# Transformer block: gated delta rule, differential attention, and routed mixture of experts

A Trainium2 kernel in raw Bass, and a series of changes to it. Each change is traced through the code, then its result is given.

The kernel runs one block over 256 tokens of width 1024: input projections, a chunked delta-rule path, an attention path with a relative position bias, and 32 routed experts taken four per token. Each engine has its own instruction stream, and the Pool, ScalarE, DVE and PE streams all walk one Python list, `sched`, so that they agree on the order of stages. The PE writes the PSUM tensor `pb`, whose regions psA and psB are counted full in s_psA and s_psB and counted free in s_psAf and s_psBf. The expert part is a nested run-time loop, nr rounds by 32 experts: the PE gathers rows, forms the up and down products and combines them, while the DVE and the ScalarE clamp, activate and copy out of PSUM. Only explicit semaphores order the engines, and most loop waits compare a semaphore with the trip number k = r * E + e.

## The inputs

The reference program's inputs, by name, type and shape:

~~~text
x: float32 [1, 256, 1024]
g_mix: float32 [1, 1024]
w_in: float32 [1, 1024, 9232]
b_gate: float32 [1, 2, 1024]
conv_w: float32 [1, 4, 3072]
a_log: float32 [1, 8]
dt_bias: float32 [1, 8]
g_delta_out: float32 [1, 128]
q_norm: float32 [1, 64]
k_norm: float32 [1, 64]
lambda_q1: float32 [1, 64]
lambda_k1: float32 [1, 64]
lambda_q2: float32 [1, 64]
lambda_k2: float32 [1, 64]
g_subln: float32 [1, 128]
rel_bias: float32 [32, 8]
w_o: float32 [1, 1024, 1024]
g_ffn: float32 [1, 1024]
w_router: float32 [1, 1024, 32]
b_router: float32 [1, 32]
w_up: float32 [1, 32, 1024, 2048]
b_up: float32 [1, 32, 2048]
w_down: float32 [1, 32, 1024, 1024]
b_down: float32 [1, 32, 1024]
~~~

## The kernel

This version passes the check below. Parts that the changes do not touch are left out, as marked.

~~~python
import math
from contextlib import ExitStack
import concourse.bass as bass
import numpy as np
from concourse import mybir
F32 = mybir.dt.float32
BF16 = mybir.dt.bfloat16
I32 = mybir.dt.int32
U32 = mybir.dt.uint32
ALU = mybir.AluOpType
ACT = mybir.ActivationFunctionType
AX_X = mybir.AxisListType.X
P = 128
EPS = 1e-6
LAM_INIT = 0.8 - 0.6 * math.exp(-0.3 * 0)
LIMIT = 7.0
ALPHA = 1.702
MAX_DISTANCE = 128
TOP_K = 4
SLOTS = 64
FUTURE = -1e30
def bucket_ranges(n_buckets, seq):
    exact = n_buckets // 2
    n = np.arange(seq)
    nf = np.maximum(n, 1).astype(np.float32)
    far = exact + (np.log(nf / exact) / math.log(MAX_DISTANCE / exact) * (n_buckets - exact)).astype(np.int32)
    b = np.where(n < exact, n, np.minimum(far, n_buckets - 1))
    return [(int(n[b == i].min()), int(n[b == i].max())) for i in range(n_buckets)]
def block_kernel(nc, x, g_mix, w_in, b_gate, conv_w, a_log, dt_bias, g_delta_out, q_norm, k_norm,
                 lambda_q1, lambda_k1, lambda_q2, lambda_k2, g_subln, rel_bias, w_o, g_ffn,
                 w_router, b_router, w_up, b_up, w_down, b_down, out):
    _, T, D = x.shape
    NB = T // P
    KC = D // P
    H = D // P
    E = w_router.shape[2]
    F = w_down.shape[2]
    NBUCK = rel_bias.shape[0]
    assert NB == 2 and KC == 8 and F == D and E == 32
    C_Q, C_K, C_V, C_Z, C_BA = 0, D, 2 * D, 3 * D, 4 * D
    C_QD = 4 * D + 2 * H
    C_KD, C_VD, C_GA, C_GB = C_QD + D, C_QD + 2 * D, C_QD + 3 * D, C_QD + 4 * D
    GROUPS = [("k", C_K), ("q", C_Q), ("v", C_V), ("qd", C_QD), ("kd", C_KD), ("vd", C_VD),
              ("z", C_Z), ("ga", C_GA), ("gb", C_GB)]
    NT = 8 * len(GROUPS)
    NPIECE = NT // 4
# ... lines 47 to 70 left out
        sched.append(g)
        if i < len(fill):
            sched += fill[i]
    for f in fill[len(gdn):]:
        sched += f
    late = [("tile", t) for t in range(48, 72)]
    for s_ in [("nd", 3, 0), ("nd", 3, 1)] + [("on", h) for h in range(H)] + [("nr", 4), ("nd", 4, 0), ("nd", 4, 1), ("t5",)]:
        sched.append(s_)
        if s_[0] != "on" or s_[1] % 3 == 2:
            sched.append(late.pop(0))
    for i, s_ in enumerate(attn):
        sched.append(s_)
        if i % 2 and late:
            sched.append(late.pop(0))
    sched += late + [("nr", 5), ("nd", 5, 0), ("nd", 5, 1)]
    half_no = {it: i for i, it in enumerate([i for i in sched if i[0] in ("tile", "vd")])}
    norm_no = {it: i for i, it in enumerate([i for i in sched if i[0] in ("nsum", "on")])}
    nr_no = {it: i + 1 for i, it in enumerate([i for i in sched if i[0] == "nr"])}
    MAPS = {0: 1, 1: 1, 2: 2, 3: 2, 4: 1, 5: 1}
    USES = {"gr": "A", "g1": "AB", "g2": "AB", "g2t": "A", "sq": "AB", "upd": "AB", "m1": "AB", "m2": "AB",
            "f1": "A", "f2": "A", "nd": "A", "t5": "AB"}
    O_USES = {("o1", 0): "A", ("o2", 0): "AB", ("o1", 1): "A", ("o2", 1): "B", ("o3", 1): "A"}
    nA, nB, a_, b_ = {}, {}, 0, 0
    for it in sched:
        use = USES.get(it[0]) or O_USES.get(it, "")
        if "A" in use:
            nA[it] = a_
# ... lines 98 to 101 left out
    GA, GB = nA[("o3", 1)] + 1, nB[("o2", 1)] + 1
    nds = [i for i in sched if i[0] == "nd"]
    ctx = ExitStack()
    with ctx:
        ctx.enter_context(nc.allow_non_contiguous_dma(reason="small parameter vectors"))
        def sb(name, shape, dt=F32):
            return ctx.enter_context(nc.sbuf_tensor(name, shape, dt))
        def sem(name):
            return ctx.enter_context(nc.semaphore(name))
# ... lines 111 to 117 left out
        dl = sb("dl", [P, H * P])
        qk = sb("qk", [P, NB, H, P])
        qdec = sb("qdec", [P, H, P])
        atq = sb("atq", [P, H, T])
        atk = sb("atk", [P, H, T])
        atv = sb("atv", [P, NB, D])
        consts = sb("consts", [P, 13, P])
        ident, ones, tri, tri_s, low_s, bd64, nbd16, m32, m64, m128, map0, map1, flip = (consts[:, i, :] for i in range(13))
        par_rows = sb("par_rows", [P, P])
        par = sb("par", [P, P])
        par2 = sb("par2", [P, 40])
        wba = sb("wba", [P, KC, 2 * H])
        sm = sb("sm", [P, 520])
        rowbuf = sb("rowbuf", [8, 416])
        xn = ra[:, :].rearrange("p (b d) -> p b d", b=NB)
        A_ = ra[:, 0:D].rearrange("p (h j) -> p h j", h=H)
        X_ = ra[:, D:2 * D].rearrange("p (h j) -> p h j", h=H)
# ... lines 135 to 137 left out
        S_, T_, AE, XE = mats[:, 4], mats[:, 5], mats[:, 6], mats[:, 7]
# ... lines 139 to 154 left out
        pb = ctx.enter_context(nc.psum_tensor("pb", [P, 8, 512], F32))
        def half(i):
            return pb[:, i % 2, 0:T]
# ... lines 158 to 168 left out
        r_dram = nc.dram_tensor("t5_rows", [8, 384], F32)
        def small(i, n=16):
            return sm[:, i:i + n]
# ... lines 172 to 195 left out
        def rs(g):
            return small(264 + 32 * g, 16 * MAPS[g])
# ... lines 198 to 208 left out
        GT = moe2[:, 1536:1792]
# ... lines 210 to 274 left out
        def w_piece(n):
            if n < NPIECE:
                c = GROUPS[n // 2][1] + 512 * (n % 2)
                return win[:, c:c + 512].rearrange("(k p) n -> p k n", p=P)
            return w_o[0][:, 512 * (n - NPIECE):512 * (n - NPIECE) + 512].rearrange("(k p) n -> p k n", p=P)
        def piece_at(n):
            s = 2 * places[n]
            return ring[:, s:s + 2, :].rearrange("p s (k n) -> p (s k) n", n=512)
        def piece_count(n):
            return 16 * places[:n + 1].count(places[n])
        @block.sync
        def _(sp):
            def slab(e, j):
                if j < 8:
                    src = w_up[0, e] if isinstance(e, int) else w_up[0, bass.ds(e, 1)].rearrange("a p n -> (a p) n")
                    return src[j * P:(j + 1) * P, :]
                src = w_down[0, e] if isinstance(e, int) else w_down[0, bass.ds(e, 1)].rearrange("a p n -> (a p) n")
                return src[(j - 8) * 2 * P:(j - 7) * 2 * P, :].rearrange("(c p) n -> p c n", p=P)
            def slot(j):
                return ring[:, j, :] if j < 8 else ring[:, j, :].rearrange("p (c n) -> p c n", c=2)
# ... lines 295 to 326 left out
        def _(pool):
            n = [0]
            def link(ins):
                n[0] += 1
                ins.then_inc(s_pool, 1)
                pool.wait_ge(s_pool, n[0])
# ... lines 333 to 342 left out
            for i, src in enumerate((q_norm, k_norm)):
                for m in range(2):
                    pool.dma_start(rows2[34 + i:35 + i, 64 * m:64 * m + 64], src[0:1, :]).then_inc(s_par, 16)
            pool.dma_start(dtb, dt_bias[0:1, :].to_broadcast([P, H])).then_inc(s_small, 16)
            pool.dma_start(alog, a_log[0:1, :].to_broadcast([P, H])).then_inc(s_small, 16)
            for i, src in enumerate((lambda_q1, lambda_k1, lambda_q2, lambda_k2)):
                pool.dma_start(lamrow[:, i, :], src[0:1, :].to_broadcast([P, 64])).then_inc(s_small, 16)
            pool.dma_start(rowbuf[:, 384:384 - 0 + 16], rel_bias.rearrange("b h -> h b")[:, 0:16]).then_inc(s_small, 16)
            pool.dma_start(rowbuf[:, 400:416], rel_bias.rearrange("b h -> h b")[:, 16:32]).then_inc(s_small, 16)
            pool.memset(flip, 0.0)
            for m in (ident, ones, tri, tri_s, low_s):
                pool.memset(m, 0.0 if m is ident else 1.0)
            pool.memset(map0[:, 0:64], 1.0)
            pool.memset(map0[:, 64:P], 0.0)
            pool.memset(map1[:, 0:64], 0.0)
            pool.memset(map1[:, 64:P], 1.0)
            link(pool.memset(m128, 1.0))
            pool.affine_select(out=ident, in_=ident, compare_op=ALU.not_equal, fill=1.0, base=0, pattern=[[-1, P]], channel_multiplier=1)
            pool.affine_select(out=flip, in_=flip, compare_op=ALU.not_equal, fill=1.0, base=1 - P, pattern=[[1, P]], channel_multiplier=1)
            pool.affine_select(out=tri, in_=tri, compare_op=ALU.is_ge, fill=0.0, base=0, pattern=[[1, P]], channel_multiplier=-1)
            pool.affine_select(out=tri_s, in_=tri_s, compare_op=ALU.is_gt, fill=0.0, base=0, pattern=[[1, P]], channel_multiplier=-1)
            pool.affine_select(out=low_s, in_=low_s, compare_op=ALU.is_gt, fill=0.0, base=0, pattern=[[-1, P]], channel_multiplier=1)
            for m, w in ((nbd16, 16), (m32, 32), (bd64, 64)):
                v = m.rearrange("p (b w) -> p b w", w=w)
                o = m128.rearrange("p (b w) -> p b w", w=w)
# ... lines 368 to 377 left out
            pool.sem_inc(s_const, 1)
            pool.wait_ge(s_small, 16 * 8)
            pool.memset(rowbuf[:, T:384], FUTURE)
            for i, (lo, hi) in enumerate(bucket_ranges(NBUCK, T)):
# ... lines 382 to 385 left out
            for it in sched:
                if it == ("on", 0):
                    pool.wait_ge(s_t5st, 16)
                    pool.wait_ge(s_psAf, GA)
                    for h in range(H):
                        pool.dma_start(bias5[:, h, :], bass.AP(r_dram, h * 384, [[1, P], [1, T]])).then_inc(s_t5, 16)
                if it[0] == "gr":
                    b = it[1]
                    pool.wait_ge(s_dex, 2 * b + 2)
                    pool.tensor_tensor(decl, decl, spread(low_s), ALU.mult).then_inc(s_dm, 1)
                    pool.tensor_tensor(qk[:, b], qk[:, b], spread(tri), ALU.mult).then_inc(s_dm, 1)
                if it[0] == "g1" and it[1] == 1:
                    pool.wait_ge(s_eg, 1)
                    pool.tensor_tensor(qdec[:, :, :], qdec[:, :, :], qT[:, :, P:T], ALU.mult).then_inc(s_qd, 1)
                if it[0] == "g2":
                    b = it[1]
                    pool.wait_ge(s_psAf, nA[it] + 1)
                    link(pool.tensor_tensor(Pm[0], X_, spread(nbd16), ALU.mult))
                    link(pool.tensor_tensor(Qm[0], A_, spread(nbd16), ALU.mult))
                    pool.tensor_tensor(S_, Pm[0], spread(ident), ALU.add)
                    pool.tensor_tensor(T_, Qm[0], spread(ident), ALU.add)
                    pool.tensor_tensor(AE, A_, spread(m32), ALU.mult)
                    pool.tensor_tensor(XE, X_, spread(m32), ALU.mult).then_inc(s_E, 1)
                if it[0] == "m1":
                    _, b, m = it
                    pool.wait_ge(s_psA, nA[it] + 1)
                    pool.wait_ge(s_psB, nB[it] + 1)
                    nxt = (m64, m128)[m]
                    pool.tensor_tensor(AE, A_, spread(nxt), ALU.mult)
# ... lines 415 to 421 left out
            pool.iota(iota_s, [[0, 2], [1, SLOTS]], base=0, channel_multiplier=0, allow_small_or_imprecise_dtypes=True)
            pool.iota(iota_e, [[1, E]], base=0, channel_multiplier=0, allow_small_or_imprecise_dtypes=True).then_inc(s_const, 1)
        @block.scalar
        def _(act_e):
            sc = nc.scalar
            def row_squares(dst):
                for b in range(NB):
                    sc.activation(dst[:, b, :], xt[:, b, :], ACT.Square, accum_out=ss[:, b:b + 1]).then_inc(s_ss, 1)
            act_e.wait_ge(s_x, 16)
            row_squares(xn)
            def root(i, a, of):
                act_e.wait_ge(s_var, i + 1)
                sc.activation(a, of, ACT.Sqrt).then_inc(s_root, 1)
            root(0, rr, rt2)
            act_e.wait_ge(s_small, 16 * 8)
            sc.activation(alog, alog, ACT.Exp).then_inc(s_bact, 1)
            act_e.wait_ge(s_lam, 1)
            sc.activation(lamv[:, 0:2], lamv[:, 0:2], ACT.Exp).then_inc(s_lam, 1)
            def take_tile(t):
                act_e.wait_ge(s_pj, half_no[("tile", t)] + 1)
                src = half(half_no[("tile", t)])
                if t < 24:
                    sc.copy(cT[:, t, :], src).then_inc(s_pjf, 1)
                    if t >= 1:
                        conv_sigmoid(t - 1)
                    if 2 <= t < 18:
                        square(("nsum", t - 2), cT[:, t - 2, :])
                elif t < 40:
                    if t == 24:
                        conv_sigmoid(23)
                    square(("nsum", t), src)
                    sc.copy((atq if t < 32 else atk)[:, t % 8, :], src).then_inc(s_pjf, 1)
                else:
                    h, g = t % 8, (t - 48) // 8
                    if g == 2:
                        if h == 0:
                            act_e.wait_ge(s_psB, GB)
                        sc.activation(gb_[:, h, :], src, ACT.Sigmoid, bias=bgb_c[:, h:h + 1]).then_inc(s_pjf, 1)
                        return
                    if g == 0 and h == 0:
                        act_e.wait_ge(s_psA, GA)
                    i = 8 * g + h
                    if i >= 2:
                        act_e.wait_ge(s_gate, i - 1)
                    if g == 0:
                        sc.activation(zb[:, i % 2, :], src, ACT.Sigmoid)
                        sc.copy(zg[:, h, :], src).then_inc(s_pjf, 1)
                    else:
                        sc.activation(zb[:, i % 2, :], src, ACT.Sigmoid, bias=bga_c[:, h:h + 1]).then_inc(s_pjf, 1)
            def conv_sigmoid(t):
                act_e.wait_ge(s_conv, t + 1)
                if t >= 2:
                    act_e.wait_ge(s_silu, t - 1)
                sc.activation(sg[t % 2], acc[t % 2], ACT.Sigmoid).then_inc(s_sig, 1)
            def square(key, src):
                i = norm_no[key]
                if key[0] == "nsum" and key[1] < 16:
                    act_e.wait_ge(s_silu, key[1] + 1)
                if i >= 2:
                    act_e.wait_ge(s_nmm, i - 1)
                sc.activation(sqb[:, i % 2, :], src, ACT.Square).then_inc(s_sq, 1)
            def takeA(it, dst, src=psA):
                act_e.wait_ge(s_psA, nA[it] + 1)
                sc.copy(dst, src).then_inc(s_psAf, 1)
            for it in sched:
                if it[0] == "tile":
                    take_tile(it[1])
                elif it[0] == "vd":
# ... lines 490 to 492 left out
                    act_e.wait_ge(s_silu, 24)
                    sc.copy(atv[:, b, 512 * hf:512 * hf + 512], pb[:, n % 2, :]).then_inc(s_pjf, 1)
                elif it[0] == "nr":
                    root(nr_no[it], rs(it[1]), rt[:, 0:16 * MAPS[it[1]]])
# ... lines 497 to 506 left out
                elif it[0] == "gr":
                    b = it[1]
                    if b == 1:
                        act_e.wait_ge(s_psA, nA[it] + 1)
                        sc.activation(qdec[:, :, :], psA, ACT.Exp).then_inc(s_eg, 1)
                    else:
# ... lines 513 to 529 left out
                elif it[0] == "on":
                    act_e.wait_ge(s_psAf, GA)
                    act_e.wait_ge(s_psBf, GB)
                    square(it, oT[:, it[1], :])
                elif it[0] == "a1":
# ... lines 535 to 542 left out
                elif it[0] == "a2":
                    h = it[1]
                    act_e.wait_ge(s_atr, h + 1)
                    if h >= 2:
                        act_e.wait_ge(s_od, h - 1)
                    sc.copy(aT[h % 2], pb[:, 6, 0:3 * P].rearrange("p (k q) -> p k q", k=3)).then_inc(s_aT, 1)
                elif it[0] == "a3":
                    h = it[1]
# ... lines 551 to 555 left out
                    sc.activation(sqb[:, h % 2, :], pb[:, 7, 0:T], ACT.Square)
                    sc.copy(atq[:, h, :], pb[:, 7, 0:T]).then_inc(s_ode, 1)
            act_e.wait_ge(s_x1, NB)
            row_squares(xn)
# ... lines 560 to 562 left out
                sc.activation(wtop[:, b, :], top8[:, b, 0:TOP_K], ACT.Exp, bias=t4[:, b:b + 1], accum_out=s4[:, b:b + 1]).then_inc(s_tex, 1)
            act_e.wait_ge(s_plan, 1)
            nr = act_e.value_load(nr_i[0:1, 0:1], min_val=1, max_val=T // SLOTS)
            with act_e.Fori(0, nr) as r:
                with act_e.Fori(0, E) as e:
                    n = r * E + e
                    act_e.wait_ge(s_glu, n + 1)
                    sc.activation(sgm, glu, ACT.Sigmoid, scale=ALPHA).then_inc(s_sgm, 1)
                    act_e.wait_ge(s_actr, n + 1)
                    sc.copy(moe2[:, 512:1024], pb[:, 3, :]).then_inc(s_actT, 1)
                    act_e.wait_ge(s_gtr, n + 1)
                    act_e.wait_ge(s_comb, n + 1)
                    sc.copy(GT, pb[:, 3, 0:T]).then_inc(s_GT, 1)
                    act_e.wait_ge(s_dn, n + 1)
                    sc.copy(ys, pb[:, 2, :]).then_inc(s_ys, 1)
        @block.vector
        def _(dve):
            v = nc.vector
            n = [0]
            def link(ins):
                n[0] += 1
                ins.then_inc(s_dve, 1)
                dve.wait_ge(s_dve, n[0])
            def roots(i, y, x_, inv):
                v.reciprocal(inv, x_).then_inc(s_var, 1)
                dve.wait_ge(s_root, i + 1)
                link(v.tensor_tensor(inv, y, y, ALU.mult))
                link(v.tensor_tensor(x_, x_, inv, ALU.mult))
                link(v.tensor_scalar(x_, x_, -0.5, 1.5, ALU.mult, ALU.add))
                link(v.tensor_tensor(y, y, x_, ALU.mult))
            def rows_normalised(i, count):
                dve.wait_ge(s_ss, count)
                link(v.tensor_scalar(ss, ss, 1.0 / D, EPS, ALU.mult, ALU.add))
                roots(i, rr, ss, rt2)
                for b in range(NB):
                    v.tensor_scalar(xn[:, b, :], xt[:, b, :], rr[:, b:b + 1], None, ALU.mult).then_inc(s_xn, 1)
            def transposes_taken(gain, count0):
                for i in range(4):
                    b, c0 = i // 2, 4 * (i % 2)
                    dve.wait_ge(s_tr, count0 + i + 1)
                    v.tensor_tensor(hT[:, c0:c0 + 4, b * P:(b + 1) * P], pb[:, 2 + i, :].rearrange("p (c t) -> p c t", c=4),
                                    gain[:, c0:c0 + 4, None].to_broadcast([P, 4, P]), ALU.mult).then_inc(s_hT, 1)
# ... lines 605 to 607 left out
            link(v.tensor_copy(par2[:, 0:36], pb[:, 6, 128:164]))
            v.tensor_scalar(par2[:, 32:33], par2[:, 32:33], math.sqrt(P), None, ALU.mult)
            v.tensor_scalar(par2[:, 33:34], par2[:, 33:34], math.sqrt(P) * (1.0 - LAM_INIT), None, ALU.mult)
            v.scalar_tensor_tensor(out=qn_c, in0=qn_c, scalar=math.sqrt(64), in1=kn_c, op0=ALU.mult, op1=ALU.mult).then_inc(s_parc, 1)
            dve.wait_ge(s_parc, 1)
            transposes_taken(gmix_c, 0)
            dve.wait_ge(s_small, 16 * 8)
            link(v.tensor_tensor(lamrow[:, 0, :], lamrow[:, 0, :], lamrow[:, 1, :], ALU.mult))
            link(v.tensor_tensor(lamrow[:, 2, :], lamrow[:, 2, :], lamrow[:, 3, :], ALU.mult))
            v.tensor_reduce(lamv[:, 0:1], lamrow[:, 0, :], AX_X, ALU.add)
            v.tensor_reduce(lamv[:, 1:2], lamrow[:, 2, :], AX_X, ALU.add).then_inc(s_lam, 1)
            dve.wait_ge(s_lam, 2)
            link(v.tensor_tensor(lamc[:, 0:1], lamv[:, 1:2], lamv[:, 0:1], ALU.subtract))
# ... lines 621 to 634 left out
            def silu(t):
                dve.wait_ge(s_sig, t + 1)
                v.tensor_tensor(cT[:, t, :], acc[t % 2], sg[t % 2], ALU.mult).then_inc(s_silu, 1)
            def takeA(it):
                dve.wait_ge(s_psA, nA[it] + 1)
            def takeB(it):
                dve.wait_ge(s_psB, nB[it] + 1)
            def per_head(dst, src, col, done):
                for h in range(H):
                    ins = v.tensor_scalar(dst[:, h], src[:, h], col[:, h:h + 1], None, ALU.mult)
                ins.then_inc(done, 1)
            for it in sched:
# ... lines 647 to 702 left out
                elif it[0] == "gr":
# ... lines 704 to 715 left out
                    if b:
                        dve.wait_ge(s_psAf, nA[("g1", 0)] + 1)
                    link(v.tensor_tensor(decl, psA, gc[:, b, :, None].to_broadcast([P, H, P]), ALU.subtract))
                    link(v.tensor_scalar(qk[:, b], decl, 0.0, None, ALU.min))
# ... lines 720 to 722 left out
                elif it[0] == "g1":
# ... lines 724 to 726 left out
                    for h in range(H):
                        ins = v.scalar_tensor_tensor(out=A_[:, h], in0=psA[:, h], scalar=beta[:, b, h:h + 1], in1=decl[:, h], op0=ALU.mult, op1=ALU.mult)
                    ins.then_inc(s_psAf, 1)
                    takeB(it)
                    v.tensor_tensor(qk[:, b], qk[:, b], psB, ALU.mult).then_inc(s_psBf, 1)
                elif it[0] == "g2":
                    b = it[1]
# ... lines 734 to 740 left out
                elif it[0] == "sq":
                    takeB(it)
                    v.tensor_copy(Qm[(it[2] + 1) % 2], psB).then_inc(s_psBf, 1)
                elif it[0] in ("upd", "m2"):
                    op = ALU.add if it[0] == "upd" else ALU.subtract
                    takeA(it)
                    takeB(it)
                    v.tensor_tensor(S_, S_, psA, op).then_inc(s_psAf, 1)
                    v.tensor_tensor(T_, T_, psB, op).then_inc(s_psBf, 1)
                elif it[0] == "m1":
                    takeB(it)
                    v.tensor_copy(Qm[0], psB).then_inc(s_psBf, 1)
                elif it[0] == "f2":
                    takeA(it)
                    v.tensor_tensor(S_, S_, psA, ALU.subtract).then_inc(s_psAf, 1)
                elif it == ("o2", 0):
                    takeB(it)
                    v.tensor_copy(oT[:, :, 0:P], psB).then_inc(s_psBf, 1)
                elif it == ("o2", 1):
                    takeB(it)
                    v.tensor_copy(VN1, psB).then_inc(s_psBf, 1)
                elif it == ("o3", 1):
                    takeA(it)
                    v.tensor_copy(oT[:, :, P:T], psA).then_inc(s_psAf, 1)
                elif it[0] == "t5":
                    takeA(it)
                    takeB(it)
                    v.tensor_copy(kn[:, 0:D], psA_f).then_inc(s_psAf, 1)
                    v.tensor_copy(kn[:, D:2 * D], psB_f).then_inc(s_psBf, 1)
                elif it[0] == "a1":
                    h = it[1]
                    dve.wait_ge(s_lg, h + 1)
                    if h == 0:
                        dve.wait_ge(s_psBf, nB[("t5",)] + 1)
                    if h >= 2:
                        dve.wait_ge(s_ex, h - 1)
                    b0 = 2 + 2 * (h % 2)
                    rq = rs(2).rearrange("p (b h m) -> p b h m", b=NB, m=2)
                    for m in range(2):
                        v.scalar_tensor_tensor(out=lgt[h % 2][:, m, 0:T], in0=pb[:, b0 + m, 0:T], scalar=rq[:, 1, h, m:m + 1], in1=bias5[:, h, :], op0=ALU.mult, op1=ALU.add)
# ... lines 781 to 799 left out
            dve.wait_ge(s_gate, 16)
            dve.wait_ge(s_psAf, nA[("nd", 5, 1)] + 1)
            for h in range(H):
                v.tensor_tensor(oT[:, h, :], oT[:, h, :], zg[:, h, :], ALU.mult)
# ... lines 804 to 851 left out
            def select(col):
                for b in range(NB):
                    ins = v.tensor_scalar(sel[:, b, :], iota_s[:, 0:SLOTS], posm[:, b, col], None, ALU.is_equal)
                ins.then_inc(s_sel, 1)
            def take_gathered():
                v.tensor_tensor(xg, pb[:, 3, :].rearrange("p (c s) -> p c s", c=8),
                                gffn_c[:, :, None].to_broadcast([P, KC, SLOTS]), ALU.mult).then_inc(s_xg, 1)
            dve.wait_ge(s_plan, 1)
            select(slice(0, 1))
            dve.wait_ge(s_gath, 1)
            take_gathered()
            nr = dve.value_load(nr_i[0:1, 0:1], min_val=1, max_val=T // SLOTS)
            with dve.Fori(0, nr) as r:
                with dve.Fori(0, E) as e:
                    k = r * E + e
                    dve.wait_ge(s_gath, k + 1)
                    select(bass.ds(k + 1, 1))
                    dve.wait_ge(s_gtr, k)
                    for b in range(NB):
                        ins = v.tensor_scalar(selg[:, b, :], iota_s, posm[:, b, bass.ds(k, 1)], gate4[:, b, bass.ds(k, 1)], ALU.is_equal, ALU.mult)
                    ins.then_inc(s_selg, 1)
                    dve.wait_ge(s_up, k + 1)
                    pairs = pb[:, 0:2, :].rearrange("p n (f two) -> p n f two", two=2)
                    g2, l2 = glu.rearrange("p (n f) -> p n f", n=2), lin.rearrange("p (n f) -> p n f", n=2)
                    v.tensor_scalar(g2, pairs[:, :, :, 0], LIMIT, None, ALU.min).then_inc(s_glu, 1)
                    v.tensor_scalar(l2, pairs[:, :, :, 1], LIMIT, -LIMIT, ALU.min, ALU.max).then_inc(s_lin, 1)
                    v.tensor_copy(selE[:, :], seleye[:, bass.ds(k + 1, 1)].to_broadcast([96, SLOTS])).then_inc(s_sele, 1)
                    dve.wait_ge(s_gath, k + 2)
                    take_gathered()
                    dve.wait_ge(s_sgm, k + 1)
                    v.tensor_tensor(sgm, sgm, glu, ALU.mult).then_inc(s_mdve, 1)
                    dve.wait_ge(s_mdve, k + 1)
                    dve.wait_ge(s_lin, k + 1)
                    dve.wait_ge(s_actr, k)
                    v.scalar_tensor_tensor(out=act, in0=lin, scalar=1.0, in1=sgm, op0=ALU.add, op1=ALU.mult).then_inc(s_actv, 1)
            dve.wait_ge(s_fin, 1)
            for b in range(NB):
                v.tensor_tensor(xt[:, b, :], xt[:, b, :], pb[:, 4 + 2 * b:6 + 2 * b, :].rearrange("p n j -> p (n j)"), ALU.add).then_inc(s_res, 1)
        @block.tensor
        def _(pe):
            mm = nc.tensor.matmul
            def transposes(count_ready):
                for i in range(4):
                    b, c0 = i // 2, 4 * (i % 2)
                    pe.wait_ge(s_xn, count_ready + b + 1)
                    for c in range(4):
                        ins = nc.tensor.transpose(pb[:, 2 + i, c * P:(c + 1) * P], xn[:, b, (c0 + c) * P:(c0 + c + 1) * P], ident)
                    ins.then_inc(s_tr, 1)
            pe.wait_ge(s_const, 1)
            pe.wait_ge(s_par, 16 * 21)
            nc.tensor.transpose(pb[:, 6, 0:96], par_rows[0:96, :], ident[0:96, 0:96])
            nc.tensor.transpose(pb[:, 6, 128:164], rn[0:36, 0:P], ident[0:36, 0:36]).then_inc(s_ptr, 1)
            transposes(0)
            pe.wait_ge(s_hT, 4)
            pe.wait_ge(s_parc, 1)
            def half_free(n):
                if n >= 2:
                    pe.wait_ge(s_pjf, n - 1)
            def startA(it):
                pe.wait_ge(s_psAf, nA[it])
            def startB(it):
                pe.wait_ge(s_psBf, nB[it])
            def heads(ps, lhs, rhs, start=True, stop=True):
                for h in range(H):
                    ins = mm(ps[:, h], lhs(h), rhs(h), start=start, stop=stop)
                return ins
            for it in sched:
# ... lines 919 to 1017 left out
                elif it[0] == "upd":
# ... lines 1019 to 1022 left out
                    heads(psA, lambda h: q[:, h], lambda h: S_[:, h]).then_inc(s_psA, 1)
                    heads(psB, lambda h: p[:, h], lambda h: T_[:, h]).then_inc(s_psB, 1)
                elif it[0] == "m1":
                    _, b, m = it
                    startA(it)
                    startB(it)
                    pe.wait_ge(s_E, 3 * b + m + 1)
                    heads(psA, lambda h: AE[:, h], lambda h: S_[:, h]).then_inc(s_psA, 1)
                    heads(psB, lambda h: XE[:, h], lambda h: T_[:, h]).then_inc(s_psB, 1)
                elif it[0] == "m2":
                    startA(it)
                    startB(it)
                    heads(psA, lambda h: T_[:, h], lambda h: Pm[0][:, h]).then_inc(s_psA, 1)
                    heads(psB, lambda h: S_[:, h], lambda h: Qm[0][:, h]).then_inc(s_psB, 1)
                elif it[0] == "f1":
                    startA(it)
                    pe.wait_ge(s_psBf, nB[("m2", it[1], 1)] + 1)
                    pe.wait_ge(s_E, 3 * it[1] + 3)
                    heads(psA, lambda h: AE[:, h], lambda h: S_[:, h]).then_inc(s_psA, 1)
                elif it[0] == "f2":
                    startA(it)
                    heads(psA, lambda h: T_[:, h], lambda h: Pm[0][:, h]).then_inc(s_psA, 1)
                elif it == ("o1", 0):
                    startA(it)
                    heads(psA, lambda h: S_[:, h], lambda h: vb[:, h]).then_inc(s_psA, 1)
                elif it == ("o2", 0):
                    startA(it)
                    startB(it)
                    heads(psA, lambda h: kend[:, h], lambda h: VN0[:, h]).then_inc(s_psA, 1)
                    heads(psB, lambda h: VN0[:, h], lambda h: qk[:, 0, h]).then_inc(s_psB, 1)
                elif it == ("o1", 1):
                    startA(it)
                    heads(psA, lambda h: nkbg[:, h], lambda h: S_[:, h]).then_inc(s_psA, 1)
                elif it == ("o2", 1):
                    startB(it)
                    pe.wait_ge(s_psAf, nA[("o1", 1)] + 1)
                    for h in range(H):
                        mm(psB[:, h], S_[:, h], vb[:, h], start=True, stop=False)
                        ins = mm(psB[:, h], WT[:, h], state[:, h], start=False, stop=True)
                    ins.then_inc(s_psB, 1)
                elif it == ("o3", 1):
                    startA(it)
                    pe.wait_ge(s_qd, 1)
                    pe.wait_ge(s_psBf, nB[("o2", 1)] + 1)
                    for h in range(H):
                        mm(psA[:, h], state[:, h], qdec[:, h], start=True, stop=False)
                        ins = mm(psA[:, h], VN1[:, h], qk[:, 1, h], start=False, stop=True)
                    ins.then_inc(s_psA, 1)
                elif it[0] == "t5":
                    startA(it)
                    startB(it)
                    pe.wait_ge(s_t5, 16 * H)
                    for i in range(4):
                        ins = mm(pb[:, 2 + i, :], flip, kn[:, 512 * i:512 * i + 512], start=True, stop=True)
                        if i % 2:
                            ins.then_inc((s_psA, s_psB)[i // 2], 1)
                elif it[0] == "a1":
                    h = it[1]
                    b0 = 2 + 2 * (h % 2)
                    if h == 0:
                        pe.wait_ge(s_psAf, nA[("t5",)] + 1)
                        pe.wait_ge(s_psBf, nB[("t5",)] + 1)
                    if h >= 2:
                        pe.wait_ge(s_nm, h - 1)
                    for m in range(2):
                        rows = slice(64 * m, 64 * m + 64)
                        mm(pb[:, b0 + m, 0:T], atq[rows, h, P:T], atk[rows, h, :], start=True, stop=True)
                        ins = mm(pb[:, b0 + m, T:T + P], atq[rows, h, 0:P], atk[rows, h, 0:P], start=True, stop=True)
# ... lines 1091 to 1099 left out
                elif it[0] == "a3":
# ... lines 1101 to 1109 left out
                    mm(pb[:, 7, P:T], val[1], aT[h % 2][:, 1], start=False, stop=True)
                    mm(pb[:, 7, 0:P], val[0], aT[h % 2][:, 2], start=True, stop=True).then_inc(s_od, 1)
                elif it[0] == "a4":
                    h = it[1]
# ... lines 1114 to 1141 left out
            mm(pb[:, 6, 128:160], ones, cho[:, 0, :], start=True, stop=False)
            mm(pb[:, 6, 128:160], ones, cho[:, 1, :], start=False, stop=True).then_inc(s_cs, 1)
            for b in range(NB):
                ins = nc.tensor.transpose(pb[0:E, 3, b * P:(b + 1) * P], gat[:, b, :], ident)
# ... lines 1146 to 1150 left out
            def gather():
                for c in range(KC):
                    for b in range(NB):
                        ins = mm(pb[:, 3, c * SLOTS:(c + 1) * SLOTS], xn[:, b, c * P:(c + 1) * P], sel[:, b, :], start=(b == 0), stop=(b == NB - 1))
                ins.then_inc(s_gath, 1)
            def combine():
                for b in range(NB):
                    for n in range(2):
                        rows = slice(64 * n, 64 * n + 64)
                        ins = mm(pb[:, 4 + 2 * b + n, :], GT[rows, b * P:(b + 1) * P], ys[rows, :], start=False, stop=True, skip_group_check=True)
                return ins
            pe.wait_ge(s_sel, 1)
            gather()
            nr = pe.value_load(nr_i[0:1, 0:1], min_val=1, max_val=T // SLOTS)
            with pe.Fori(0, nr) as r:
                with pe.Fori(0, E) as e:
                    k = r * E + e
                    pe.wait_ge(s_sele, k + 1)
                    pe.wait_ge(s_xg, k + 1)
                    pe.wait_ge(s_lin, k)
                    pe.wait_ge(s_glu, k)
                    for n in range(2):
                        for hf in range(2):
                            mm(pb[64 * hf:64 * hf + 64, n, :], selE[:, :], bup3[:, (2 * hf + n) * 512:(2 * hf + n + 1) * 512], start=True, stop=False, skip_group_check=True)
                    for c in range(KC):
                        pe.wait_ge(s_slab[c], k * 16 + 16)
                        for n in range(2):
                            for hf in range(2):
                                ins = mm(pb[64 * hf:64 * hf + 64, n, :], xg[:, c, :], ring[:, c, (2 * hf + n) * 512:(2 * hf + n + 1) * 512], start=False, stop=(c == KC - 1), skip_group_check=True)
                        if c < KC - 1:
                            ins.then_inc(s_sused, 1)
                        else:
                            ins.then_inc(s_up, 1)
                    pe.wait_ge(s_GT, k)
                    pe.wait_ge(s_ys, k)
                    combine().then_inc(s_comb, 1)
                    pe.wait_ge(s_up, k + 1)
                    pe.sem_inc(s_sused, 1)
                    pe.wait_ge(s_sel, k + 2)
                    gather()
                    pe.wait_ge(s_actv, k + 1)
                    pe.wait_ge(s_xg, k + 2)
                    for j in range(4):
                        ins = nc.tensor.transpose(pb[:, 3, j * P:(j + 1) * P], act[:, j * P:(j + 1) * P], ident)
                    ins.then_inc(s_actr, 1)
                    pe.wait_ge(s_selg, k + 1)
                    pe.wait_ge(s_actT, k + 1)
                    for b in range(NB):
                        ins = nc.tensor.transpose(pb[:, 3, b * P:(b + 1) * P], selg[:, b, :], ident)
                    ins.then_inc(s_gtr, 1)
                    for c in range(KC):
                        j, hf_in = c % 4, c // 4
# ... lines 1203 to 1205 left out
                            ins = mm(pb[64 * hf:64 * hf + 64, 2, :], actT[:, j, hf_in, :], ring[:, 8 + c // 2, (c % 2) * 1024 + hf * 512:(c % 2) * 1024 + hf * 512 + 512], start=(c == 0), stop=(c == KC - 1), skip_group_check=True)
                        if c % 2 == 1 and c < KC - 1:
                            ins.then_inc(s_sused, 1)
                    ins.then_inc(s_dn, 1)
                    pe.wait_ge(s_dn, k + 1)
                    pe.sem_inc(s_sused, 1)
                    pe.wait_ge(s_GT, k + 1)
            pe.wait_ge(s_ys, nr * E)
            combine().then_inc(s_fin, 1)
_INS = ["x", "g_mix", "w_in", "b_gate", "conv_w", "a_log", "dt_bias", "g_delta_out", "q_norm", "k_norm",
        "lambda_q1", "lambda_k1", "lambda_q2", "lambda_k2", "g_subln", "rel_bias", "w_o", "g_ffn",
        "w_router", "b_router", "w_up", "b_up", "w_down", "b_down"]
def kernel(**inputs):
    import concourse.bacc as bacc
# ... lines 1220 to 1222 left out
    for name in _INS:
        a = np.ascontiguousarray(inputs[name])
        arrays[f"in_{name}_dram"] = a
        args.append(nc.dram_tensor(f"in_{name}_dram", a.shape, mybir.dt.from_np(a.dtype), kind="ExternalInput").ap())
    o = nc.dram_tensor("out_dram", inputs["x"].shape, F32, kind="ExternalOutput").ap()
# ... lines 1228 to 1231 left out
~~~

## The check

Each version is built for the chip and then run in the instruction-level simulator with its race detector on. The run must end, and the outputs must be finite and agree with the reference within bounds. A version can fail by a data race (a PSUM bank conflict among them), a semaphore race, a deadlock, NaN or inf, wrong values, a read of memory that it has not written, or a refusal by the build. The simulator fills memory that was never written with NaN and refuses most reads of bytes that still belong to an earlier tile.

## Change 1, to the kernel above

~~~diff
--- before.py
+++ after.py
@@ -566,11 +566,11 @@
             with act_e.Fori(0, nr) as r:
                 with act_e.Fori(0, E) as e:
                     n = r * E + e
-                    act_e.wait_ge(s_glu, n + 1)
+                    act_e.wait_ge(s_glu, n + 2)
                     sc.activation(sgm, glu, ACT.Sigmoid, scale=ALPHA).then_inc(s_sgm, 1)
-                    act_e.wait_ge(s_actr, n + 1)
+                    act_e.wait_ge(s_actr, n + 2)
                     sc.copy(moe2[:, 512:1024], pb[:, 3, :]).then_inc(s_actT, 1)
-                    act_e.wait_ge(s_gtr, n + 1)
+                    act_e.wait_ge(s_gtr, n + 2)
                     act_e.wait_ge(s_comb, n + 1)
                     sc.copy(GT, pb[:, 3, 0:T]).then_inc(s_GT, 1)
                     act_e.wait_ge(s_dn, n + 1)
@@ -857,6 +857,8 @@
                 v.tensor_tensor(xg, pb[:, 3, :].rearrange("p (c s) -> p c s", c=8),
                                 gffn_c[:, :, None].to_broadcast([P, KC, SLOTS]), ALU.mult).then_inc(s_xg, 1)
             dve.wait_ge(s_plan, 1)
+            for s_ in (s_GT, s_ys, s_glu, s_lin):
+                dve.sem_inc(s_, 1)
             select(slice(0, 1))
             dve.wait_ge(s_gath, 1)
             take_gathered()
@@ -866,7 +868,7 @@
                     k = r * E + e
                     dve.wait_ge(s_gath, k + 1)
                     select(bass.ds(k + 1, 1))
-                    dve.wait_ge(s_gtr, k)
+                    dve.wait_ge(s_gtr, k + 1)
                     for b in range(NB):
                         ins = v.tensor_scalar(selg[:, b, :], iota_s, posm[:, b, bass.ds(k, 1)], gate4[:, b, bass.ds(k, 1)], ALU.is_equal, ALU.mult)
                     ins.then_inc(s_selg, 1)
@@ -881,8 +883,8 @@
                     dve.wait_ge(s_sgm, k + 1)
                     v.tensor_tensor(sgm, sgm, glu, ALU.mult).then_inc(s_mdve, 1)
                     dve.wait_ge(s_mdve, k + 1)
-                    dve.wait_ge(s_lin, k + 1)
-                    dve.wait_ge(s_actr, k)
+                    dve.wait_ge(s_lin, k + 2)
+                    dve.wait_ge(s_actr, k + 1)
                     v.scalar_tensor_tensor(out=act, in0=lin, scalar=1.0, in1=sgm, op0=ALU.add, op1=ALU.mult).then_inc(s_actv, 1)
             dve.wait_ge(s_fin, 1)
             for b in range(NB):
@@ -1161,14 +1163,16 @@
                 return ins
             pe.wait_ge(s_sel, 1)
             gather()
+            pe.sem_inc(s_gtr, 1)
+            pe.sem_inc(s_actr, 1)
             nr = pe.value_load(nr_i[0:1, 0:1], min_val=1, max_val=T // SLOTS)
             with pe.Fori(0, nr) as r:
                 with pe.Fori(0, E) as e:
                     k = r * E + e
                     pe.wait_ge(s_sele, k + 1)
                     pe.wait_ge(s_xg, k + 1)
-                    pe.wait_ge(s_lin, k)
-                    pe.wait_ge(s_glu, k)
+                    pe.wait_ge(s_glu, k + 1)
+                    pe.wait_ge(s_lin, k + 1)
                     for n in range(2):
                         for hf in range(2):
                             mm(pb[64 * hf:64 * hf + 64, n, :], selE[:, :], bup3[:, (2 * hf + n) * 512:(2 * hf + n + 1) * 512], start=True, stop=False, skip_group_check=True)
@@ -1181,8 +1185,8 @@
                             ins.then_inc(s_sused, 1)
                         else:
                             ins.then_inc(s_up, 1)
-                    pe.wait_ge(s_GT, k)
-                    pe.wait_ge(s_ys, k)
+                    pe.wait_ge(s_GT, k + 1)
+                    pe.wait_ge(s_ys, k + 1)
                     combine().then_inc(s_comb, 1)
                     pe.wait_ge(s_up, k + 1)
                     pe.sem_inc(s_sused, 1)
@@ -1209,8 +1213,8 @@
                     ins.then_inc(s_dn, 1)
                     pe.wait_ge(s_dn, k + 1)
                     pe.sem_inc(s_sused, 1)
-                    pe.wait_ge(s_GT, k + 1)
-            pe.wait_ge(s_ys, nr * E)
+                    pe.wait_ge(s_GT, k + 2)
+            pe.wait_ge(s_ys, nr * E + 1)
             combine().then_inc(s_fin, 1)
 _INS = ["x", "g_mix", "w_in", "b_gate", "conv_w", "a_log", "dt_bias", "g_delta_out", "q_norm", "k_norm",
         "lambda_q1", "lambda_k1", "lambda_q2", "lambda_k2", "g_subln", "rel_bias", "w_o", "g_ffn",
~~~

The change gives s_GT, s_ys, s_glu, s_lin, s_gtr and s_actr one extra increment ahead of the expert loop and raises the waits on them by one. Two things are to be checked: whether every wait on these six semaphores still stands for the same completed instruction, and whether the DVE's early increments of s_GT and s_ys are ordered against the ScalarE's own increments of them.

With the early increment, s_lin stands at k + 2 after iteration k's `l2` op, and the other five semaphores also reach k + 2 after their own op of iteration k. Each printed wait rises by the same one. `dve.wait_ge(s_lin, k + 2)` asks for this iteration's lin, `dve.wait_ge(s_actr, k + 1)` for the previous iteration's transposes, and `pe.wait_ge(s_ys, nr * E + 1)` for the last ys copy. Each wait keeps its instruction.

The ScalarE's first copy into GT stands behind `act_e.wait_ge(s_comb, n + 1)`. The first combine waits for s_GT and s_ys at 1, which only the DVE's increments supply at that point. The first ys copy waits for s_dn, whose matmuls the PE issues after that combine. Both DVE increments therefore come first.

No stream parks at k = 0. The four `dve.sem_inc(s_, 1)` need only s_plan. The PE's two follow `gather()`, which needs s_sel at 1, and `select(slice(0, 1))` supplies that before the loop.

Verdict: it passes the check.

Result: the version passed the check.

## Change 2, on top of change 1

~~~diff
--- before.py
+++ after.py
@@ -455,11 +455,11 @@
                     h, g = t % 8, (t - 48) // 8
                     if g == 2:
                         if h == 0:
-                            act_e.wait_ge(s_psB, GB)
+                            act_e.wait_ge(s_psB, nB[("g2", 1)] + 1)
                         sc.activation(gb_[:, h, :], src, ACT.Sigmoid, bias=bgb_c[:, h:h + 1]).then_inc(s_pjf, 1)
                         return
                     if g == 0 and h == 0:
-                        act_e.wait_ge(s_psA, GA)
+                        act_e.wait_ge(s_psA, nA[("g2t", 1)] + 1)
                     i = 8 * g + h
                     if i >= 2:
                         act_e.wait_ge(s_gate, i - 1)
@@ -568,11 +568,12 @@
                     n = r * E + e
                     act_e.wait_ge(s_glu, n + 2)
                     sc.activation(sgm, glu, ACT.Sigmoid, scale=ALPHA).then_inc(s_sgm, 1)
-                    act_e.wait_ge(s_actr, n + 2)
-                    sc.copy(moe2[:, 512:1024], pb[:, 3, :]).then_inc(s_actT, 1)
-                    act_e.wait_ge(s_gtr, n + 2)
+                    act_e.wait_ge(s_gtr, n + 1)
                     act_e.wait_ge(s_comb, n + 1)
-                    sc.copy(GT, pb[:, 3, 0:T]).then_inc(s_GT, 1)
+                    sc.copy(GT, pb[:, 2, 0:T]).then_inc(s_GT, 1)
+                    for j in range(2):
+                        act_e.wait_ge(s_actr, 2 * n + j + 1)
+                        sc.copy(moe2[:, 512 + 256 * j:768 + 256 * j], pb[:, j, 0:256]).then_inc(s_actT, 1)
                     act_e.wait_ge(s_dn, n + 1)
                     sc.copy(ys, pb[:, 2, :]).then_inc(s_ys, 1)
         @block.vector
@@ -611,7 +612,7 @@
             v.scalar_tensor_tensor(out=qn_c, in0=qn_c, scalar=math.sqrt(64), in1=kn_c, op0=ALU.mult, op1=ALU.mult).then_inc(s_parc, 1)
             dve.wait_ge(s_parc, 1)
             transposes_taken(gmix_c, 0)
-            dve.wait_ge(s_small, 16 * 8)
+            dve.wait_ge(s_small, 16 * 7)
             link(v.tensor_tensor(lamrow[:, 0, :], lamrow[:, 0, :], lamrow[:, 1, :], ALU.mult))
             link(v.tensor_tensor(lamrow[:, 2, :], lamrow[:, 2, :], lamrow[:, 3, :], ALU.mult))
             v.tensor_reduce(lamv[:, 0:1], lamrow[:, 0, :], AX_X, ALU.add)
~~~

The change reorders the loop's ScalarE copies, takes GT from bank 2 and actT from banks 0 and 1 under new counts, and lowers waits on s_psA, s_psB and s_small. Two things are to be checked: whether the PE's transposes write the pb regions that these copies read, and whether the increments of s_actr reach 2 * n + j + 1 for every n and j.

The PE transposes act and selg into `pb[:, 3, ...]`. The copies now read `pb[:, 2, 0:T]` and `pb[:, j, 0:256]`, where the down and up products lie, so the first place is broken. s_actr gets one early increment and one per iteration, n + 2 after iteration n, while n = 1, j = 1 asks for 4. The fourth follows iteration 2's combine, which needs s_ys at 3, and that ys copy sits behind the parked wait. Both faults lie in the expert loop.

The DVE meets `dve.wait_ge(s_small, 16 * 7)` long before, ahead of its schedule loop. Eight Pool DMAs add 16 each to s_small: dtb, alog, four rows of lamrow and two rel_bias halves, 128 in all. The Trainium skill, "DMA: Bandwidth & Descriptors", states that a DMA's 16 engines finish independently and that DMAs sharing a semaphore fill one another's count.

So 112 can come from the first seven DMAs, from the last seven, or from a set lacking lamrow row 1. The next line multiplies `lamrow[:, 0, :]` by `lamrow[:, 1, :]`. The wait does not name its producers, and a chip is exposed too.

Verdict: it fails with a semaphore race.

Result: the version failed with a semaphore race.

~~~text
SemaphoreRace: DVE (I-1140) waits for semaphore $103 small_loaded >= 112, which can be met by Pool (I-367) (incremented it to 16), Pool (I-368) (incremented it to 32), Pool (I-369) (incremented it to 48), Pool (I-370) (incremented it to 64), Pool (I-371) (incremented it to 80), Pool (I-372) (incremented it to 96), Pool (I-373) (incremented it to 112) and also by Pool (I-368) (incremented it to 32), Pool (I-369) (incremented it to 48), Pool (I-370) (incremented it to 64), Pool (I-371) (incremented it to 80), Pool (I-372) (incremented it to 96), Pool (I-373) (incremented it to 112), Pool (I-374) (incremented it to 128): on hardware the wait may pass after either.
~~~

## Change 3, to the kernel above

~~~diff
--- before.py
+++ after.py
@@ -74,7 +74,7 @@
     for f in fill[len(gdn):]:
         sched += f
     late = [("tile", t) for t in range(48, 72)]
-    for s_ in [("nd", 3, 0), ("nd", 3, 1)] + [("on", h) for h in range(H)] + [("nr", 4), ("nd", 4, 0), ("nd", 4, 1), ("t5",)]:
+    for s_ in [("nd", 3, 0), ("nd", 3, 1)] + [("on", h) for h in range(H)] + [("nr", 4), ("nd", 4, 0), ("nd", 4, 1)]:
         sched.append(s_)
         if s_[0] != "on" or s_[1] % 3 == 2:
             sched.append(late.pop(0))
@@ -88,7 +88,7 @@
     nr_no = {it: i + 1 for i, it in enumerate([i for i in sched if i[0] == "nr"])}
     MAPS = {0: 1, 1: 1, 2: 2, 3: 2, 4: 1, 5: 1}
     USES = {"gr": "A", "g1": "AB", "g2": "AB", "g2t": "A", "sq": "AB", "upd": "AB", "m1": "AB", "m2": "AB",
-            "f1": "A", "f2": "A", "nd": "A", "t5": "AB"}
+            "f1": "A", "f2": "A", "nd": "A"}
     O_USES = {("o1", 0): "A", ("o2", 0): "AB", ("o1", 1): "A", ("o2", 1): "B", ("o3", 1): "A"}
     nA, nB, a_, b_ = {}, {}, 0, 0
     for it in sched:
@@ -121,8 +121,8 @@
         atq = sb("atq", [P, H, T])
         atk = sb("atk", [P, H, T])
         atv = sb("atv", [P, NB, D])
-        consts = sb("consts", [P, 13, P])
-        ident, ones, tri, tri_s, low_s, bd64, nbd16, m32, m64, m128, map0, map1, flip = (consts[:, i, :] for i in range(13))
+        consts = sb("consts", [P, 12, P])
+        ident, ones, tri, tri_s, low_s, bd64, nbd16, m32, m64, m128, map0, map1 = (consts[:, i, :] for i in range(12))
         par_rows = sb("par_rows", [P, P])
         par = sb("par", [P, P])
         par2 = sb("par2", [P, 40])
@@ -349,7 +349,6 @@
                 pool.dma_start(lamrow[:, i, :], src[0:1, :].to_broadcast([P, 64])).then_inc(s_small, 16)
             pool.dma_start(rowbuf[:, 384:384 - 0 + 16], rel_bias.rearrange("b h -> h b")[:, 0:16]).then_inc(s_small, 16)
             pool.dma_start(rowbuf[:, 400:416], rel_bias.rearrange("b h -> h b")[:, 16:32]).then_inc(s_small, 16)
-            pool.memset(flip, 0.0)
             for m in (ident, ones, tri, tri_s, low_s):
                 pool.memset(m, 0.0 if m is ident else 1.0)
             pool.memset(map0[:, 0:64], 1.0)
@@ -358,7 +357,6 @@
             pool.memset(map1[:, 64:P], 1.0)
             link(pool.memset(m128, 1.0))
             pool.affine_select(out=ident, in_=ident, compare_op=ALU.not_equal, fill=1.0, base=0, pattern=[[-1, P]], channel_multiplier=1)
-            pool.affine_select(out=flip, in_=flip, compare_op=ALU.not_equal, fill=1.0, base=1 - P, pattern=[[1, P]], channel_multiplier=1)
             pool.affine_select(out=tri, in_=tri, compare_op=ALU.is_ge, fill=0.0, base=0, pattern=[[1, P]], channel_multiplier=-1)
             pool.affine_select(out=tri_s, in_=tri_s, compare_op=ALU.is_gt, fill=0.0, base=0, pattern=[[1, P]], channel_multiplier=-1)
             pool.affine_select(out=low_s, in_=low_s, compare_op=ALU.is_gt, fill=0.0, base=0, pattern=[[-1, P]], channel_multiplier=1)
@@ -762,16 +760,11 @@
                 elif it == ("o3", 1):
                     takeA(it)
                     v.tensor_copy(oT[:, :, P:T], psA).then_inc(s_psAf, 1)
-                elif it[0] == "t5":
-                    takeA(it)
-                    takeB(it)
-                    v.tensor_copy(kn[:, 0:D], psA_f).then_inc(s_psAf, 1)
-                    v.tensor_copy(kn[:, D:2 * D], psB_f).then_inc(s_psBf, 1)
                 elif it[0] == "a1":
                     h = it[1]
                     dve.wait_ge(s_lg, h + 1)
                     if h == 0:
-                        dve.wait_ge(s_psBf, nB[("t5",)] + 1)
+                        dve.wait_ge(s_t5, 16 * H)
                     if h >= 2:
                         dve.wait_ge(s_ex, h - 1)
                     b0 = 2 + 2 * (h % 2)
@@ -1068,20 +1061,11 @@
                         mm(psA[:, h], state[:, h], qdec[:, h], start=True, stop=False)
                         ins = mm(psA[:, h], VN1[:, h], qk[:, 1, h], start=False, stop=True)
                     ins.then_inc(s_psA, 1)
-                elif it[0] == "t5":
-                    startA(it)
-                    startB(it)
-                    pe.wait_ge(s_t5, 16 * H)
-                    for i in range(4):
-                        ins = mm(pb[:, 2 + i, :], flip, kn[:, 512 * i:512 * i + 512], start=True, stop=True)
-                        if i % 2:
-                            ins.then_inc((s_psA, s_psB)[i // 2], 1)
                 elif it[0] == "a1":
                     h = it[1]
                     b0 = 2 + 2 * (h % 2)
                     if h == 0:
-                        pe.wait_ge(s_psAf, nA[("t5",)] + 1)
-                        pe.wait_ge(s_psBf, nB[("t5",)] + 1)
+                        pe.wait_ge(s_psAf, nA[("nd", 4, 1)] + 1)
                     if h >= 2:
                         pe.wait_ge(s_nm, h - 1)
                     for m in range(2):
~~~

The change removes the t5 stage with its flip matrix, so that bias5 is used as loaded from r_dram, and a1 waits on s_t5 and the stage ("nd", 4, 1) instead. Two things are to be checked: whether each partition of bias5 holds the bias row of its own query, and whether the pb banks that a1 writes are free under the remaining waits.

The DMA pattern `bass.AP(r_dram, h * 384, [[1, P], [1, T]])` gives partition p the elements r[p + c] for c from 0 to 255. The removed flip had ones where p + row = 127, so its matmul turned this into r[127 - p + c]. In a1, `atq[rows, h, P:T]` puts query 128 + p on partition p, at distance 128 + p - c from key c, which is 255 minus the flipped index. `pool.memset(rowbuf[:, T:384], FUTURE)` agrees: an index above 255 is a key after the query.

Without the flip, partition p carries the row of query 255 - p. The two agree only at p = 63.5, so on no partition. Query 128, on partition 0, has no key masked and sees keys 129 to 255. Query 255, on partition 127, loses those same 127 keys.

The banks are in order. ("nd", 4, 1) is the last psA stage before the attention, and a1 waits for its s_psAf count. The PE passed `pe.wait_ge(s_psBf, nB[("o2", 1)] + 1)` in o3. s_t5 at 128 covers all eight loads. The attention weights, and hence the output, come out wrong.

Verdict: it gives wrong values.

Result: the version gave wrong values.

~~~text
output 0 (1, 256, 1024): relative error 3.211e-01 (under 2e-2 is asked for); farthest at (0, 2, 78): 1.6481165885925293 for -1.232177972793579
~~~

## Change 4, on top of change 1

~~~diff
--- before.py
+++ after.py
@@ -883,8 +883,8 @@
                     dve.wait_ge(s_sgm, k + 1)
                     v.tensor_tensor(sgm, sgm, glu, ALU.mult).then_inc(s_mdve, 1)
                     dve.wait_ge(s_mdve, k + 1)
-                    dve.wait_ge(s_lin, k + 2)
-                    dve.wait_ge(s_actr, k + 1)
+                    dve.wait_ge(s_lin, k + 1)
+                    dve.wait_ge(s_actr, k)
                     v.scalar_tensor_tensor(out=act, in0=lin, scalar=1.0, in1=sgm, op0=ALU.add, op1=ALU.mult).then_inc(s_actv, 1)
             dve.wait_ge(s_fin, 1)
             for b in range(NB):
~~~

The change lowers by one the DVE's waits on s_lin and s_actr before it computes act, while the early increments of both semaphores stay. Two things are to be checked: whether this iteration's write of lin is complete when the scalar_tensor_tensor reads it, and whether the PE's transposes of the previous act are complete before act is overwritten.

After the `l2` op of iteration k, s_lin stands at k + 2, so `dve.wait_ge(s_lin, k + 1)` no longer asks for this lin. Between that op and the scalar_tensor_tensor the DVE issues the selE copy, `take_gathered()` and the sgm multiply, then waits on `dve.wait_ge(s_mdve, k + 1)`. s_mdve rises once per iteration, at the multiply, so the wait holds until this multiply is complete. The Trainium skill, "VectorE: DVE Perf Modes", states that a semaphore or one intervening DVE op removes the stale same-engine read. Here three ops and a completion wait stand between, and lin is complete.

s_actr at k covers transposes only through iteration k - 2. The DVE has, however, already passed `dve.wait_ge(s_gtr, k + 1)` in this iteration, which with the early increment means the selg transposes of iteration k - 1. The PE issued those after its wait on s_actT at k. The ScalarE gives that count only after s_actr reached k + 1, the act transposes of iteration k - 1. The old act has been read before it is overwritten. At k = 0 there is no previous act.

Verdict: it passes the check.

Result: the version passed the check.

## Change 5, on top of change 1

~~~diff
--- before.py
+++ after.py
@@ -1171,8 +1171,8 @@
                     k = r * E + e
                     pe.wait_ge(s_sele, k + 1)
                     pe.wait_ge(s_xg, k + 1)
-                    pe.wait_ge(s_glu, k + 1)
-                    pe.wait_ge(s_lin, k + 1)
+                    pe.wait_ge(s_lin, k)
+                    pe.wait_ge(s_glu, k)
                     for n in range(2):
                         for hf in range(2):
                             mm(pb[64 * hf:64 * hf + 64, n, :], selE[:, :], bup3[:, (2 * hf + n) * 512:(2 * hf + n + 1) * 512], start=True, stop=False, skip_group_check=True)
~~~

The change lowers by one the PE's waits on s_lin and s_glu before the bias matmuls, and swaps their order, while the early increments stay. Two things are to be checked: whether s_sele and s_xg at k + 1 imply that the DVE has finished reading the previous iteration's pb[:, 0:2], and whether earlier readers of those banks have finished when k is 0.

s_xg rises once at the `take_gathered()` before the loop and once per iteration, so `pe.wait_ge(s_xg, k + 1)` asks for the one in iteration k - 1. The DVE issues it after the two tensor_scalar ops that read `pairs`, and the selE copy that raises s_sele also follows them. Semaphores alone close the order too. In iteration k - 1 the PE waited for s_actv at k. The act op behind it had waited for s_lin at k + 1, and for the sgm product, which needs the ScalarE's sigmoid and so s_glu at k + 1. With the early increments those counts are the reads of `pb[:, 0:2]` in iteration k - 1, so the bias matmuls overwrite banks that have been read.

At k = 0 the lowered waits ask for 0 and pass at once. The former value 1 came from `dve.sem_inc(s_, 1)`, which the DVE runs after s_plan and before `select(slice(0, 1))`. s_xg at 1 comes from the `take_gathered()` after that select, so it implies everything that the early s_glu and s_lin implied. The swapped order of the two waits changes nothing, because both must pass.

Verdict: it passes the check.

Result: the version passed the check.
